# A change to a kernel

A Trainium2 kernel in Tile. Each change is traced through the code before it is run; then its result is given, and at the end why.

## The inputs

From the reference program:

~~~python
D_MODEL = 1024
BATCH = 1
SEQ = 1024
DEPTH = 2
N_EVEN = (DEPTH + 1) // 2
N_ODD = DEPTH // 2
HG_HEADS = 4
HG_DK = 128
HG_DV = 128
HG_WIDTH = HG_HEADS * HG_DK
HG_CHUNK = 32
CV_CH = D_MODEL - HG_HEADS * HG_DV
CV_K = 31
IN_COLS = 4 * HG_WIDTH + 2 * CV_CH
POOL_WINDOWS = (2, 4, 8, 16)
POOL_GROUPS = len(POOL_WINDOWS)
POOL_CH = D_MODEL // POOL_GROUPS
MEM_LEN = 256
XA_HEADS = 4
XA_DH = D_MODEL // XA_HEADS
D_FF = -(-(8 * D_MODEL) // (3 * 256)) * 256
ALPHA = (2 * DEPTH) ** 0.25
BETA = (8 * DEPTH) ** -0.25
LN_EPS = 1e-5
RMS_EPS = 1e-6
kernel_name = "hgrn2_conformer_pool_hybrid_deepnorm"
_drawn_inputs = setup_inputs
def setup_inputs(seed: int = 0) -> dict:
    key = jax.random.key(seed)
    ks = jax.random.split(key, 32)
    f32 = jnp.float32
    nrm = lambda k, shape, scale: jax.random.normal(k, shape, f32) * scale
    gain = lambda k, shape: 1.0 + 0.02 * jax.random.normal(k, shape, f32)
    bias = lambda k, shape: 0.02 * jax.random.normal(k, shape, f32)
    d = D_MODEL
    return {
        "x": jax.random.normal(ks[0], (BATCH, SEQ, d), f32),
        "mem": jax.random.normal(ks[1], (BATCH, MEM_LEN, d), f32),
        "lb_param": nrm(ks[2], (DEPTH + 1, HG_WIDTH), 0.1),
        "mem_ln_g": gain(ks[3], (d,)),
        "mem_ln_b": bias(ks[4], (d,)),
        "ab_w_in": nrm(ks[5], (N_EVEN, d, IN_COLS), d ** -0.5),
        "hg_norm_g": gain(ks[6], (N_EVEN, HG_HEADS * HG_DV)),
        "cv_w": nrm(ks[7], (N_EVEN, CV_K, 1, CV_CH), CV_K ** -0.5),
        "cv_b": bias(ks[8], (N_EVEN, CV_CH)),
        "cv_ln_g": gain(ks[9], (N_EVEN, CV_CH)),
        "cv_ln_b": bias(ks[10], (N_EVEN, CV_CH)),
        "ab_w_out": nrm(ks[11], (N_EVEN, d, d), BETA * d ** -0.5),
        "pool_w": nrm(ks[12], (N_ODD, POOL_GROUPS, POOL_CH, POOL_CH), BETA * POOL_CH ** -0.5),
        "pool_scale": gain(ks[13], (N_ODD, d)),
        "ln_mix_g": gain(ks[14], (DEPTH, d)),
        "ln_mix_b": bias(ks[15], (DEPTH, d)),
        "xa_wq": nrm(ks[16], (DEPTH, d, d), d ** -0.5),
        "xa_wk": nrm(ks[17], (DEPTH, d, d), d ** -0.5),
        "xa_wv": nrm(ks[18], (DEPTH, d, d), d ** -0.5),
        "xa_wo": nrm(ks[19], (DEPTH, d, d), BETA * d ** -0.5),
        "ln_xa_g": gain(ks[20], (DEPTH, d)),
        "ln_xa_b": bias(ks[21], (DEPTH, d)),
        "ffn_wg": nrm(ks[22], (DEPTH, d, D_FF), d ** -0.5),
        "ffn_wu": nrm(ks[23], (DEPTH, d, D_FF), d ** -0.5),
        "ffn_wd": nrm(ks[24], (DEPTH, D_FF, d), BETA * D_FF ** -0.5),
        "ln_ffn_g": gain(ks[25], (DEPTH, d)),
        "ln_ffn_b": bias(ks[26], (DEPTH, d)),
    }
def setup_inputs(seed=0):
    import zlib
    import numpy as np
    out = dict(_drawn_inputs(seed))
    spreads = {}
    factors = {'lb_param': 6.198,
     'mem_ln_g': 8.0,
     'mem_ln_b': 5.569,
     'hg_norm_g': 8.0,
     'cv_b': 8.0,
     'cv_ln_g': 8.0,
     'cv_ln_b': 8.0,
     'pool_scale': 8.0}
    for name, (base, spread) in spreads.items():
        noise = np.random.default_rng([zlib.crc32(name.encode()), seed]).standard_normal(out[name].shape)
        drawn = base * np.exp(spread * noise) if base else spread * noise
        out[name] = __import__('jax').numpy.asarray(drawn.astype(out[name].dtype))
    for name, factor in factors.items():
        out[name] = (out[name] * factor).astype(out[name].dtype)
    return out
~~~

## The kernel

This version passes the check below. Parts that the changes do not touch are left out, as marked.

~~~python
from contextlib import ExitStack
import concourse.bass as bass
import concourse.tile as tile
from concourse import mybir
from concourse._compat import with_exitstack
F32 = mybir.dt.float32
F32R = mybir.dt.float32r
BF16 = mybir.dt.bfloat16
U32 = mybir.dt.uint32
AF = mybir.ActivationFunctionType
ALU = mybir.AluOpType
AX = mybir.AxisListType
P = 128
S = 1024
D = 1024
DC = D // P
NT = S // P
FF = 2816
NFF = FF // P
HF = NFF // 2
MEM = 256
HEADS = 4
CH = 32
CVK = 31
DEPTH = 2
ALPHA = (2 * DEPTH) ** 0.25
LN_EPS = 1e-5
RMS_EPS = 1e-6
SM_SCALE = (D // HEADS) ** -0.5
POOL_WINDOWS = (2, 4, 8, 16)
ORDER_A = (1, 2, 5, 6, 3, 7, 4)
ORDER_D = (1, 5, 6, 3, 7, 4, 2)
ORDER_P = (1, 2, 6, 5, 7, 3, 4)
CHAIN = {1: 1, 6: 1, 7: 1, 4: 1, 5: 5, 3: 5, 2: 2}
ENDS = (4, 3, 2)
DOWN_A = {1: 0, 2: 1, 4: 2, 5: 3, 6: 4, 7: 5, 3: 6}
DOWN_B = {1: (0, 0), 5: (0, 1), 6: (1, 1), 4: (1, 0)}
AFFINE = {(1, 2): ((0, "vector"), (4, "gpsimd")), (1, 3): ((1, "vector"),), (1, 4): ((2, "vector"), (5, "gpsimd")),
          (1, 5): ((3, "vector"),), (5, 1): ((6, "gpsimd"),), (5, 3): ((7, "vector"),)}
C_LB = 0
C_HG = C_LB + 12
C_CVW = C_HG + 4
C_CVB = C_CVW + 4 * CVK
C_CLG = C_CVB + 4
C_CLB = C_CLG + 4
C_XG = C_CLB + 4
C_XB = C_XG + 8 * DEPTH
C_END = C_XB + 8 * DEPTH
K_ID = 0
K_CAUSAL = K_ID + P
K_CHUNK = K_CAUSAL + P
K_PREV = K_CHUNK + 4
K_BAND = K_PREV + 4 * 16
K_END = K_BAND + 4 * 2 * P
class Weights:
    def __init__(self, k):
        self.k = k
        self.items = []
        self.pos = self.loaded = self.split = 0
        self.split_ahead = 1
        self.lo_engine = ("vector",)
    def add(self, src, shape, scale=None, raw=False, page=False):
        self.items.append(dict(src=src, shape=shape, scale=scale, keep=raw or page, page=page))
    def load(self, parts=None):
        k, it = self.k, self.items[self.loaded]
        if it["page"]:
            it["raw"] = k.page(f"wp{self.loaded}", it["shape"])
        else:
            it["raw"] = k.raw.tile([P] + it["shape"], F32, tag="raw", name=f"raw{self.loaded}")
        if parts is None:
            k.nc.sync.dma_start(it["raw"], it["src"])
        else:
            for c in parts:
                k.nc.sync.dma_start(it["raw"][:, c, :], it["src"][:, c, :])
        self.loaded += 1
        return it["raw"]
    def parts(self):
        k, it, n = self.k, self.items[self.split], self.split
        it.pop("raw")
        it["hi"] = k.page(f"wh{n}", it["shape"], F32R)
        it["lo"] = k.page(f"wl{n}", it["shape"], F32R)
        self.split += 1
        return it["hi"], it["lo"]
    def split_next(self):
        k, it, n = self.k, self.items[self.split], self.split
        if it["keep"]:
            self.split += 1
            return
        raw = it.pop("raw")
        if it["scale"] is not None:
            r4 = raw.rearrange("p (g u) c -> p g u c", u=2)
            k.nc.vector.tensor_tensor(r4, r4, it["scale"](), op=ALU.mult)
        hi = k.page(f"wh{n}", it["shape"], F32R)
        lo = k.page(f"wl{n}", it["shape"], F32R)
        k.nc.scalar.copy(hi, raw)
        eng = getattr(k.nc, self.lo_engine[n % len(self.lo_engine)])
        eng.tensor_tensor(lo, raw, hi.bitcast(F32), op=ALU.subtract)
        it["hi"], it["lo"] = hi, lo
        self.split += 1
    def ahead(self, n_split, n_dma):
        while self.split < min(len(self.items), self.pos + n_split):
            if self.loaded <= self.split:
                self.load()
            self.split_next()
        while self.loaded < min(len(self.items), self.pos + n_dma):
            self.load()
    def take(self):
        self.ahead(1, 1)
        it = self.items[self.pos]
        self.pos += 1
        self.ahead(self.split_ahead, self.split_ahead + 3)
        return it.pop("raw") if it["keep"] else (it.pop("hi"), it.pop("lo"))
class Kern:
    def __init__(self, ctx, tc, a):
        self.tc, self.nc, self.a = tc, tc.nc, a
        nc = self.nc
        self.pool = ctx.enter_context(tc.tile_pool(name="pages", bufs=a["n_pages"]))
        self.raw = ctx.enter_context(tc.tile_pool(name="rawp", bufs=4))
        dram = ctx.enter_context(tc.tile_pool(name="dram", bufs=1, space=bass.MemoryType.DRAM))
        self.xD = [dram.tile([P, D], F32, name=f"xD{t}") for t in range(NT)]
        self.hD = [dram.tile([7, P, min(2, HF - c), 512], F32, name=f"hD{c}") for c in range(0, HF, 2)]
        self.memT = [dram.tile([P, 4, MEM], F32, name=f"memT{q}") for q in range(2)]
        self.tmp = ctx.enter_context(tc.tile_pool(name="tmp", bufs=4))
        self.small = ctx.enter_context(tc.tile_pool(name="small", bufs=16))
        self.cst = ctx.enter_context(tc.tile_pool(name="cst", bufs=1))
        self.psum = ctx.enter_context(tc.tile_pool(name="psum", bufs=8, space=bass.MemoryType.PSUM))
        self.n = 0
        self.w = Weights(self)
        self.bg = []
        self.bg2 = []
        self.bg3 = []
        self.credit = [0.0, 0.0]
        self.later = []
        self.AT = [None, None]
    def page(self, name, shape, dt=F32):
        self.n += 1
        return self.pool.tile([P] + shape, dt, tag="pg", name=f"{name}_{self.n}")
    def t2(self, name, shape, dt=F32, tag="t2", bufs=4):
        self.n += 1
        return self.tmp.tile([P] + shape, dt, tag=tag, bufs=bufs, name=f"{name}_{self.n}")
    def sm(self, name, n):
        self.n += 1
        return self.small.tile([P, n], F32, tag="sm", name=f"{name}_{self.n}")
    def ps(self, name, shape=(512,)):
        self.n += 1
        return self.psum.tile([P] + list(shape), F32, tag="ps", name=f"{name}_{self.n}")
    @staticmethod
    def _step(q, n):
        while q and n > 0:
            try:
                next(q[0])
                n -= 1
            except StopIteration:
                q.pop(0)
    def pump(self, n=1, n2=1):
        self._step(self.bg3, 1)
        for i, (q, c) in enumerate(((self.bg, n), (self.bg2, n2))):
            self.credit[i] += c
            k = int(self.credit[i])
            self.credit[i] -= k
            self._step(q, k)
    def drain(self):
        while self.bg or self.bg2:
            self.pump()
    def mm3(self, out, lh, ll, rh, rl, start, stop, more=False):
        mm = self.nc.tensor.matmul
        mm(out, ll, rh, start=start, stop=False, skip_group_check=more)
        mm(out, lh, rl, start=False, stop=False, skip_group_check=more)
        mm(out, lh, rh, start=False, stop=stop, skip_group_check=more)
    def split(self, hi, lo, src, lo_engine="vector"):
        self.nc.scalar.copy(hi, src)
        getattr(self.nc, lo_engine).tensor_tensor(lo, src, hi.bitcast(F32), op=ALU.subtract)
    def ln_params(self, g, b, n=D):
        nc = self.nc
        gt, bt = self.page("lng", [n]), self.page("lnb", [n])
        nc.sync.dma_start(gt, g.unsqueeze(0).broadcast_to([P, n]))
        nc.sync.dma_start(bt, b.unsqueeze(0).broadcast_to([P, n]))
        return gt, bt
    def rstd(self, out, var, eps):
        nc = self.nc
        nc.gpsimd.tensor_scalar(out, var, 1.0, eps, op0=ALU.mult, op1=ALU.add)
        nc.gpsimd.tensor_tensor(out, out, self.mhalf, op=ALU.pow)
    def ln_stats(self, parts, eps=LN_EPS):
        nc = self.nc
        st = self.sm("st", 6 * len(parts))
        mv = self.sm("mv", 3)
        for i, p in enumerate(parts):
            nc.vector.bn_stats(st[:, 6 * i:6 * i + 6], p)
        nc.vector.bn_aggr(mv[:, 0:2], st.rearrange("p (a b) -> p a b", b=6))
        self.rstd(mv[:, 2:3], mv[:, 1:2], eps)
        return mv
    def add_res(self, x, ps, eh, first=True, acc=None):
        sl = x[:, eh * 512:eh * 512 + 512]
        acc = None if acc is None else acc[:, eh:eh + 1]
        if first or acc is not None:
            self.nc.vector.scalar_tensor_tensor(sl, sl, ALPHA if first else 1.0, ps, op0=ALU.mult, op1=ALU.add, accum_out=acc)
        else:
            self.nc.vector.tensor_tensor(sl, sl, ps, op=ALU.add)
    def ln_a(self, x, st):
        nc = self.nc
        nc.vector.tensor_scalar(st[:, 2:3], st[:, 0:1], st[:, 1:2], -1.0 / D, op0=ALU.add, op1=ALU.mult)
        nc.scalar.activation(self.sq, x, AF.Square, bias=st[:, 2:3], accum_out=st[:, 3:4])
        nc.gpsimd.tensor_scalar(st[:, 3:4], st[:, 3:4], 1.0 / D, LN_EPS, op0=ALU.mult, op1=ALU.add)
        nc.gpsimd.tensor_tensor(st[:, 4:5], st[:, 3:4], self.mhalf, op=ALU.pow)
    def ln_b(self, x, st, gb):
        nc = self.nc
        nc.vector.scalar_tensor_tensor(x, x, st[:, 2:3], gb[0], op0=ALU.add, op1=ALU.mult)
        nc.vector.scalar_tensor_tensor(x, x, st[:, 4:5], gb[1], op0=ALU.mult, op1=ALU.add)
    def ln_n(self, x, st):
        nc = self.nc
        nc.gpsimd.tensor_tensor(st[:, 5:6], st[:, 2:3], st[:, 4:5], op=ALU.mult)
        nc.scalar.activation(x, x, AF.Identity, bias=st[:, 5:6], scale=st[:, 4:5])
    def transpose(self, out, x):
        self.nc.tensor.transpose(out, x, self.ident)
    def consts(self):
        nc, a = self.nc, self.a
        self.par = self.cst.tile([P, C_END], F32, name="par")
        nc.sync.dma_start(self.par, a["par"])
        self.kc = self.cst.tile([P, K_BAND], F32, name="kc")
        nc.sync.dma_start(self.kc, a["consts"][:, 0:K_BAND])
        self.ident = self.kc[:, K_ID:K_ID + P]
        self.causal = self.kc[:, K_CAUSAL:K_CAUSAL + P].bitcast(U32)
        self.prev = self.kc[:, K_PREV:K_PREV + 64].rearrange("p (a b) -> p a b", b=16)
        self.chmask = self.kc[:, K_CHUNK:K_CHUNK + 4]
        self.mhalf_t = self.cst.tile([P, 1], F32, name="mhalf_t")
        nc.gpsimd.memset(self.mhalf_t, -0.5)
        self.mhalf = self.mhalf_t[:, 0:1]
        self.sq = self.cst.tile([P, D], BF16, name="sq")
    def lower_bound(self):
        nc = self.nc
        lbp = self.par[:, C_LB:C_LB + 12]
        lbt = self.cst.tile([P, 32], F32, name="lbt")
# ... lines 233 to 236 left out
        for r in range(3):
            nc.vector.tensor_tensor(e[:, 4 * r:4 * r + 4], lbp[:, 4 * r:4 * r + 4], m, op=ALU.subtract)
        nc.scalar.activation(e, e, AF.Exp)
        nc.vector.tensor_tensor(s, e[:, 0:4], e[:, 4:8], op=ALU.add)
# ... lines 241 to 244 left out
    def load_xT(self):
        self.XH, self.XL = [[], []], [[], []]
        w = self.w
        dma = self.nc.sync.dma_start
        raws = [[self.page("xraw", [2, 512]) for _ in range(4)] for _ in range(2)]
        cuts = (slice(0, 1), slice(1, 2), slice(2, DC))
        r0 = w.load(cuts[:1])
        dma(raws[0][0][:, 0, :], self.a["xT"][0, 0, :, 0, :])
        for c in cuts[1:]:
            dma(r0[:, c, :], w.items[0]["src"][:, c, :])
        dma(raws[0][0][:, 1, :], self.a["xT"][0, 0, :, 1, :])
        for dp in range(1, 4):
# ... lines 257 to 261 left out
        for h in range(2):
            for dp, raw in enumerate(raws[h]):
                hi, lo = self.page("xh", [2, 512], F32R), self.page("xl", [2, 512], F32R)
                if h == 0 and dp == 0:
                    wh, wl = w.parts()
                    self.split(wh[:, cuts[0], :], wl[:, cuts[0], :], r0[:, cuts[0], :])
                    self.split(hi[:, 0, :], lo[:, 0, :], raw[:, 0, :])
                    for c in cuts[1:]:
                        self.split(wh[:, c, :], wl[:, c, :], r0[:, c, :])
                    self.split(hi[:, 1, :], lo[:, 1, :], raw[:, 1, :])
                else:
                    self.split(hi, lo, raw)
                self.XH[h].append(hi)
                self.XL[h].append(lo)
            if h == 0:
                w.split_next()
    def xT_of(self, h, kc):
        return self.XH[h][kc // 2][:, kc % 2, :], self.XL[h][kc // 2][:, kc % 2, :]
    def proj(self, banks, halves=(0, 1), pump=(1.3, 0.6), w=None, ahead=False):
        wh, wl = w or self.w.take()
        for kc in range(DC):
            for h in halves:
                xh, xl = self.xT_of(h, kc)
                self.mm3(banks[h], wh[:, kc, :], wl[:, kc, :], xh, xl, kc == 0, kc == DC - 1)
            self.pump(*pump)
            if ahead and kc in (2, 5):
                self.w.ahead(2 + (kc == 5), 4)
    def conv_taps(self, g, u):
        nc = self.nc
        acc = self.cacc[g] = self.page("cacc", [S])
        w = self.par[:, C_CVW + g * CVK:C_CVW + (g + 1) * CVK]
        nc.vector.tensor_scalar(acc, u, w[:, CVK - 1:CVK], self.par[:, C_CVB + g:C_CVB + g + 1],
                                op0=ALU.mult, op1=ALU.add)
        yield
        for s in range(1, CVK):
            j = CVK - 1 - s
            nc.vector.scalar_tensor_tensor(acc[:, s:], u[:, :S - s], w[:, j:j + 1], acc[:, s:],
                                           op0=ALU.mult, op1=ALU.add)
            yield
    def y_page(self, i, k, c):
        if (i, k, c // 2) not in self.Y:
            self.Y[i, k, c // 2] = self.page("y", [2, 512])
        return self.Y[i, k, c // 2][:, c % 2, :]
    def conv_norm(self):
        nc = self.nc
        live = {}
        for t in range(NT + 2):
            if t < NT:
# ... lines 310 to 314 left out
                yield
                nc.vector.tensor_scalar(live[t], pt, mv[:, 0:1], mv[:, 2:3], op0=ALU.subtract, op1=ALU.mult)
            yield
            if t >= 2:
                un = live.pop(t - 2)
                pb = self.ps("cvb", (4, P))
                for g in range(4):
# ... lines 322 to 348 left out
        nc.scalar.activation(kt, b, AF.Exp, scale=-1.0)
# ... lines 350 to 358 left out
    def hgrn_core(self, h, qt, kt, ke, dec, vf, sg):
# ... lines 360 to 362 left out
        live = {}
# ... lines 364 to 377 left out
        def stage_b(t):
            vk, vm, sc = live[t]
            pd = self.ps("hgd")
            nc.tensor.matmul(pd, vk[:, P:2 * P], vm.rearrange("p a b -> p (a b)"), start=True, stop=True)
            for c in range(4):
                n = 4 * t + c
                if n == S // CH - 1:
                    break
                new = self.ssp.tile([P, P], F32, tag="st", name=f"state{h}_{n}")
                nc.vector.scalar_tensor_tensor(new, sst[n], dec[:, n:n + 1], pd[:, c * P:(c + 1) * P],
                                               op0=ALU.mult, op1=ALU.add)
                sst.append(new)
# ... lines 390 to 403 left out
        def stage_d(t):
            on, po, ss = live[(t, "o")]
            nc.scalar.activation(on, po[:, 0:P], AF.Copy, scale=ss[:, 1:2])
        def stage_e(t):
            on = live.pop((t, "o"))[0]
            i, j = divmod(t, 4)
            if j == 0:
                oT[i] = self.ps("hgt")
            self.transpose(oT[i][:, j * P:(j + 1) * P], on)
            if j == 3:
                sl = slice(i * 512, i * 512 + 512)
                nc.vector.scalar_tensor_tensor(self.y_page(i, 0, h), oT[i], self.par[:, C_HG + h:C_HG + h + 1], sg[:, sl],
                                               op0=ALU.mult, op1=ALU.mult)
                self.y_ready[i] += 1
# ... lines 418 to 432 left out
    def mixer0(self):
# ... lines 434 to 437 left out
        self.ssp = self.ctx0.enter_context(self.tc.tile_pool(name="ssp", bufs=10))
        self.smb = []
        for i in range(3):
            self.smb.append(self.ssp.tile([P, P], F32, tag=f"sc{i}", bufs=1, name=f"sc{i}"))
            nc.gpsimd.memset(self.smb[i], 0.0)
        self.szero = self.ssp.tile([P, P], F32, tag="sz", bufs=1, name="szero")
        nc.gpsimd.memset(self.szero, 0.0)
        self.rmask = self.ssp.tile([P, S], BF16, tag="rm", bufs=1, name="rmask")
# ... lines 446 to 493 left out
    def out_operands(self):
        A, B = {}, {}
        for k in (1, 2):
            B[k] = [self.w.take() for _ in range(2)]
        while self.y_ready[0] < 4:
            self.pump()
        A[1] = [self.Y[0, 0, g] for g in range(2)]
        self.sides = A, B
        self.src = self.operands7(ORDER_A, lambda j, g: A[j][g], lambda j, g: B[j][g], 2)
        self.made = [next(self.src) for _ in range(2)]
    def mixer0_out(self):
# ... lines 505 to 508 left out
        A, B = self.sides
        take2 = lambda: [self.w.take() for _ in range(2)]
        Y = lambda i, k: [self.Y[i, k, g] for g in range(2)]
        def load(t):
            x[t] = self.page("x", [D])
            nc.sync.dma_start(x[t], self.a["x"][t * P:(t + 1) * P, :])
        def add(j, p, b):
            self.add_block(j, b, x[p], x[p + 4], sts[p], sts[p + 4])
            if j == 3:
                self.ln_a(x[p], sts[p])
            if j == 4:
                self.w.ahead(4 + (p + 1) // 2, 7)
                self.ln_a(x[p + 4], sts[p + 4])
                if p > 1:
                    self.ln_b(x[p + 2], sts[p + 2], gb)
        def hook(j, g):
            if j == 1:
                if g == 0:
# ... lines 527 to 557 left out
        self.last = [lambda t=t: self.ln_b(x[t], sts[t], gb) for t in (6, 7)]
# ... lines 559 to 574 left out
        for _ in range(14):
# ... lines 576 to 587 left out
    def mem_load(self):
        self.M = [self.w.take() for _ in range(2)]
# ... lines 590 to 602 left out
    def mem_k(self):
        self.KH, self.KL = [], []
        self.mem_load()
        yield from self.mem_proj(self.KH, self.KL)
    def mem_v(self, load):
        self.VH, self.VL = [], []
        if load:
            self.mem_load()
        yield from self.mem_proj(self.VH, self.VL)
        self.M = None
# ... lines 613 to 633 left out
    def combos_B(self, B, step, eng):
# ... lines 635 to 647 left out
        else:
            for g in range(2):
                tt(B[2][g], B[2][g], B[6][g], op=ALU.subtract)
            B[4] = B[2]
    def down_B(self, eng):
        tt, take = eng.tensor_tensor, self.w.take
        T, T3, B22, B21 = {}, {}, {}, {}
        def get(j, g):
            if j == 1:
                r = T[g] = take()
            elif j == 5:
                T3[g], r = take(), T[g]
                tt(r, T3[g], r, op=ALU.subtract)
            elif j == 7:
                r = T3.pop(g)
                tt(r, B22.pop(g), r, op=ALU.subtract)
            elif j == 6:
                B22[g], r = take(), T[g]
                tt(r, B22[g], r, op=ALU.subtract)
            elif j == 4:
                B21[g], r = take(), T.pop(g)
                tt(r, B21[g], r, op=ALU.subtract)
            elif j == 3:
                r = B22[g]
            else:
                r = B21.pop(g)
            return r
        return get
    def operands7(self, order, fa, fb, ng, fast=()):
        for j in order:
            for g in range(ng):
                r = []
                for f, eng in ((fa, "vector" if (j, g) in fast else "gpsimd"), (fb, "vector")):
                    src = f(j, g)
                    hi, lo = self.page("dh", list(src.shape[1:]), F32R), self.page("dl", list(src.shape[1:]), F32R)
                    self.split(hi, lo, src, eng)
                    r += [hi, lo]
                yield r
    def seven(self, order, made, src, ng, nc, look, add, hook, outer):
        left = 7 * ng
        def mm(bank, o, p, g, j):
            tk = slice(p * P, (p + 1) * P)
            for i in range(o[0].shape[1]):
                c = 2 * g + i
                self.mm3(bank, o[0][:, i, tk], o[1][:, i, tk], o[2][:, i, :], o[3][:, i, :], c == 0 and j == CHAIN[j], c == nc - 1,
                         j != CHAIN[j])
        chains = {}
        for j in order:
            hold = []
            for g in range(ng):
                hook(j, g)
                if g == 0:
                    if j == CHAIN[j]:
                        chains[j] = [self.ps(f"D{j}") for _ in range(4)]
                    banks = chains[CHAIN[j]]
                while len(made) < min(look(j), left):
                    made.append(next(src))
                o = made.pop(0)
                left -= 1
                if j == order[-1] and g >= outer:
                    hold.append((g, o))
                    continue
                for p in range(4):
                    mm(banks[p], o, p, g, j)
                    self.pump()
            for p in range(4):
                for g, o in hold:
                    mm(banks[p], o, p, g, j)
                add(j, p, banks[p])
                if j in ENDS:
                    banks[p] = None
    def add_block(self, j, b, x0, x1, s0, s1):
        x, st, eh, first = {1: (x0, None, 0, True), 2: (x0, s0, 0, False), 6: (x0, None, 1, True), 3: (x0, s0, 1, False),
                            5: (x1, None, 1, True), 7: (x1, s1, 1, False), 4: (x1, s1, 0, True)}[j]
        self.add_res(x, b, eh, first=first, acc=st)
    def blocks_T(self, tiles, layer=None, on_vector=(1, 3, 5, 7)):
# ... lines 724 to 739 left out
    def spill(self, ts):
        for t in ts:
            self.nc.scalar.dma_start(self.xD[t], self.x[t])
    def scores_T(self, h):
        f = self.blocks_T(self.x[4 * h:4 * h + 4])
        self.AT[h] = (f[:2], f[2:])
    def build_A(self):
        nc = self.nc
        KH, KL = self.KH, self.KL
        self.w.split_ahead = 2
        self.w.lo_engine = ("vector",)
        A, B = {}, {}
# ... lines 752 to 789 left out
    def softmax(self, p, pool):
# ... lines 791 to 793 left out
        nc.vector.tensor_scalar(nb, mx, -SM_SCALE, 0.0, op0=ALU.mult, op1=ALU.add)
        yield True
        for h in range(HEADS):
            nc.scalar.activation(p[:, h, :], p[:, h, :], AF.Exp, bias=nb[:, h:h + 1], scale=SM_SCALE, accum_out=sm[:, h:h + 1])
        yield True
        nc.vector.reciprocal(rs, sm)
        if pool:
            nc.gpsimd.tensor_tensor(p, p, rs.unsqueeze(2).broadcast_to([P, HEADS, MEM]), op=ALU.mult)
            return
        for h in range(HEADS):
            nc.vector.tensor_scalar(p[:, h, :], p[:, h, :], rs[:, h:h + 1], None, op0=ALU.mult)
    def softmaxes(self, ts):
        live = []
        todo = [self.softmax(self.Pm[t], t in (1, 2, 3, 4, 5, 6, 7)) for t in ts]
        while todo or live:
            if todo:
                live.append(todo.pop(0))
            for g in reversed(live[:]):
                if next(g, None) is None:
                    live.remove(g)
            yield
    def attn_scores(self):
# ... lines 816 to 818 left out
        A, B = self.sides
        first = self.softmaxes(range(4))
        def half(t, eh):
            if Pm[t] is None:
                Pm[t] = self.page("p", [HEADS, MEM])
            return Pm[t][:, 2 * eh:2 * eh + 2, :].rearrange("p a b -> p (a b)")
        def add(j, p, b):
            q, eh = {1: (p, 0), 2: (p, 0), 6: (p, 1), 3: (p, 1), 5: (p + 4, 1), 7: (p + 4, 1), 4: (p + 4, 0)}[j]
            if j in (2, 3, 7):
                tt(half(q, eh), b, half(q, eh), op=ALU.add)
            else:
                nc.scalar.copy(half(q, eh), b)
        def hook(j, g):
            if j == 6 and g == 0:
                self.combos_B(B, 3, nc.vector)
                self.combos_A(A, 3, nc.gpsimd)
            if j in (7, 4):
                next(first)
            if j == 4 and g == 1:
                self.w.ahead(4, 6)
        self.seven(ORDER_A, self.made, self.src, 2, 4, lambda j: 4 if j in (3, 7) else 3, add, hook, 2)
        next(first)
        self.first = first
    def build_VWo(self):
        nc = self.nc
        VH, VL = self.VH, self.VL
        self.w.split_ahead = 2
        A, B = {}, {}
# ... lines 847 to 850 left out
        for h in range(HEADS):
            if h == 3:
                self.w.split_ahead = 1
            if h % 2 == 0:
                for k in ((1, "12"), (2, 3))[h // 2]:
                    B[k] = [self.page("B", [2, 512]) for _ in range(2)]
            wo = [self.w.take() for _ in range(2)]
            for mc in range(2):
                if h == 0 and mc == 0:
                    next(self.first)
                next(rest, None)
                for n in range(2):
# ... lines 863 to 872 left out
                    else:
                        nc.scalar.copy(b, pv)
                if h == 1 and mc == 0:
                    f = self.blocks_T(view[:4])
                    A.update({1: f[:2], 2: f[2:]})
            if h == 2:
                self.src = self.operands7(ORDER_A, lambda j, g: A[j][g], lambda j, g: B[j][g], 2)
            if h >= 2:
                self.made.append(next(self.src))
            if h >= 2:
                for t in (0, 1) if h == 2 else (2, 3):
                    self.x[t] = self.page("x", [D])
                    nc.sync.dma_start(self.x[t], self.xD[t])
        self.made.append(next(self.src))
        self.combos_B(B, 0, nc.vector)
        f = self.blocks_T(view[4:])
# ... lines 889 to 891 left out
    def attn_out(self, layer):
        nc = self.nc
        x = self.x
        A, B = self.sides
        sts = [self.sm("lst", 6) for _ in range(NT)]
        self.w.lo_engine = ("gpsimd",)
        def add(j, p, b):
            if j == 4 and p == 0:
                self.ffn_first_half(layer)
            self.add_block(j, b, x[p], x[p + 4], sts[p], sts[p + 4])
            if j == 3:
                self.ln_a(x[p], sts[p])
            if j == 4:
                self.ln_a(x[p + 4], sts[p + 4])
                if p:
                    self.ln_n(x[p + 3], sts[p + 3])
        def hook(j, g):
            if j == 1:
                if g == 0:
# ... lines 911 to 916 left out
            if (j, g) in ((2, 1), (5, 0)):
                for t in (4 + 2 * (j == 5), 5 + 2 * (j == 5)):
                    x[t] = self.page("x", [D])
                    nc.sync.dma_start(x[t], self.xD[t])
            if j == 6 and g == 0:
                self.combos_B(B, 3, nc.vector)
# ... lines 923 to 928 left out
            if j == 4:
                self.spill((2 * g, 2 * g + 1))
        self.seven(ORDER_A, self.made, self.src, 2, 4, lambda j: 4 if j in (3, 7) else 3, add, hook, 0)
        self.ln_n(x[-1], sts[-1])
    def block(self, pages):
        r = []
        for p in pages:
            hi, lo = self.page("xh", [2, 512], F32R), self.page("xl", [2, 512], F32R)
            self.split(hi, lo, p)
            r += [(hi[:, j, :], lo[:, j, :]) for j in range(2)]
        return r
    def ffn_first_half(self, layer):
        self.XF = self.blocks_T(self.x[:4], layer, (5, 7))
        self.XB = {1: self.block(self.XF[:2]), 2: self.block(self.XF[2:])}
    def ffn(self, layer):
        nc = self.nc
        tt = nc.vector.tensor_tensor
        X = self.XB
        f0, self.XF = self.XF, None
        def operand(src, lo_engine="vector"):
            pg = self.page("op", [2, 4, P], F32R)
            nc.scalar.copy(pg[:, 0], src)
            getattr(nc, lo_engine).tensor_tensor(pg[:, 1], src, pg[:, 0].bitcast(F32), op=ALU.subtract)
            return [(pg[:, 0, k, :], pg[:, 1, k, :]) for k in range(4)]
        def operands(order, lo_engine="vector"):
            r0, r1 = self.w.take(), self.w.take()
            a11, a12, a21, a22 = r0[:, :4], r0[:, 4:], r1[:, :4], r1[:, 4:]
            s = self.page("s", [2, 4, P])
            s1, s2 = s[:, 0], s[:, 1]
            eng = getattr(nc, lo_engine).tensor_tensor
            done = set()
            def need(n):
                if n in done:
                    return
                done.add(n)
                if n == 1:
                    eng(s1, a21, a22, op=ALU.add)
                elif n == 2:
                    need(1)
                    eng(s2, s1, a11, op=ALU.subtract)
                elif n == 3:
                    need(1)
                    eng(a21, a11, a21, op=ALU.subtract)
                else:
                    need(2)
                    eng(a12, a12, s2, op=ALU.subtract)
            src = {1: a11, 2: a12, 3: a12, 4: a22, 5: s1, 6: s2, 7: a21}
            for j in order:
                if j in (3, 5, 6, 7):
                    need({3: 4, 5: 1, 6: 2, 7: 3}[j])
                yield operand(src[j], lo_engine)
        def product(bank, w, x, first):
            for k in range(4):
                self.mm3(bank, w[k][0], w[k][1], x[k][0], x[k][1], k == 0 and first, k == 3, not first)
        later = self.later
        def store(c, h):
            a11, a21, a12, a22 = h[0][:, 0, :], h[0][:, 1, :], h[1][:, 0, :], h[1][:, 1, :]
            s12, s34 = self.page("s12", [2, 512]), self.page("s34", [2, 512])
            s1, s2, s3, s4 = s12[:, 0, :], s12[:, 1, :], s34[:, 0, :], s34[:, 1, :]
            gp = nc.gpsimd.tensor_tensor
            gp(s1, a21, a22, op=ALU.add)
            gp(s3, a11, a21, op=ALU.subtract)
            gp(s2, s1, a11, op=ALU.subtract)
            gp(s4, a12, s2, op=ALU.subtract)
            dst = self.hD[c // 2][:, :, c % 2, :]
            def put(lo, src):
                return lambda: nc.scalar.dma_start(dst[lo:lo + src.shape[1]].rearrange("s p n -> p s n"), src)
            later.extend([(0, put(0, h[0][:, 0:1, :])), (0, put(1, h[1])), (3, put(3, s12)), (4, put(5, s34))])
        def finish(m, st, i, j, add, bank):
            g = st["g"][i][:, j, :]
            if m % 2 == 0:
                if add is None:
                    nc.scalar.activation(g, bank, AF.Silu)
                else:
                    tt(g, bank, add, op=ALU.add)
                    nc.scalar.activation(g, g, AF.Silu)
            else:
                h = st["h"][i][:, j, :]
                if add is None:
                    tt(h, bank, g, op=ALU.mult)
                else:
                    tt(h, bank, add, op=ALU.add)
                    tt(h, h, g, op=ALU.mult)
                st["n"] += 1
                if st["n"] == 4:
                    store(m // 2, st["h"])
        pair = {}
        def state(m):
            if m % 2 == 0:
                pair["g"] = [self.page("sg", [2, 512]) for _ in range(2)]
                return dict(g=pair["g"])
            return dict(g=pair["g"], h=[self.page("hf", [2, 512]) for _ in range(2)], n=0)
        self.w.split_ahead = 1
        self.w.lo_engine = ("vector",)
        w4 = [self.w.take() for _ in range(2)]
        st = [state(0)]
        st.append(state(1))
        def plain(i, m, j, mid=None):
            b = self.ps("pl")
            w = w4[2 * i + m]
            for kc in range(DC):
                x = (X[1] if kc < 4 else X[2]) if j == 0 else (X[0] if kc < 4 else X[3])
                self.mm3(b, w[0][:, kc, :], w[1][:, kc, :], x[kc % 4][0], x[kc % 4][1], kc == 0, kc == DC - 1)
                if kc == 4 and mid is not None:
                    mid()
            self.emit_later()
            finish(m, st[m], i, j, None, b)
        f1 = []
        plain(0, 0, 0)
        plain(0, 1, 0)
        w4 += [self.w.take() for _ in range(2)]
        self.spill(range(4, NT))
        plain(1, 0, 0, lambda: f1.extend(self.blocks_T(self.x[4:], layer)))
        X[0] = self.block(f1[:2])
        X[3] = self.block(f1[2:])
        plain(1, 1, 0)
        for i in range(2):
            tt(f0[i], f1[i], f0[i], op=ALU.subtract)
        X[5] = self.block(f0[:2])
        plain(0, 0, 1)
        for i in range(2):
            tt(f0[i], f1[2 + i], f0[i], op=ALU.subtract)
        X[6] = self.block(f0[:2])
        plain(0, 1, 1)
        for i in range(2):
            tt(f1[i], f1[2 + i], f1[i], op=ALU.subtract)
        X[7] = self.block(f1[:2])
        plain(1, 0, 1)
        self.w.split_ahead = 0
        order = ORDER_P
        def all_ops():
            for m in range(2, NFF):
                yield from operands(order)
        src = all_ops()
        made = [next(src) for _ in range(3)]
        for i in range(2):
            tt(f0[2 + i], f0[2 + i], f0[i], op=ALU.subtract)
        X[4] = self.block(f0[2:])
        plain(1, 1, 1)
        X.pop(0)
        f0 = f1 = w4 = None
        stream = [(m, j) for m in range(2, NFF) for j in order]
        self.down_ops = self.down_operands()
        self.down_made = []
        banks, u = {}, {}
        for n, (m, j) in enumerate(stream):
            left = len(stream) - n
            while len(made) < min(4, left):
                made.append(next(src))
            if j == 1:
                st = state(m)
            w = made.pop(0)
            if j == CHAIN[j]:
                banks[j] = self.ps(f"P{j}")
            b = banks[CHAIN[j]]
            product(b, w, X[j], j == CHAIN[j])
            if left <= 7:
                X[j] = None
            if left in (3, 1):
                self.down_made.append(next(self.down_ops))
            self.emit_later()
            if j in (1, 6, 5):
                u[j] = self.t2("u", [512])
                nc.scalar.copy(u[j], b)
            elif j == 2:
                finish(m, st, 0, 0, u.pop(1), b)
            elif j == 7:
                finish(m, st, 1, 1, u.pop(5), b)
            elif j == 3:
                finish(m, st, 0, 1, u.pop(6), b)
            else:
                finish(m, st, 1, 0, None, b)
            if j in ENDS:
                banks.pop(CHAIN[j])
            b = None
        self.XB = X = w = None
        pair.clear()
        st = None
        self.ffn_down(layer)
    def emit_later(self):
        run = [f for n, f in self.later if n <= 0]
        self.later[:] = [(n - 1, f) for n, f in self.later if n > 0]
        for f in run:
            f()
    def down_operands(self):
        return self.operands7(ORDER_D, lambda j, g: self.w.take(), self.down_B(self.nc.vector), len(self.hD))
    def ffn_down(self, layer):
        nc = self.nc
        self.w.split_ahead = 0
        self.w.lo_engine = ("gpsimd",)
        x = self.x = [None] * NT
        sts = [self.sm("lst", 5) for _ in range(NT)]
        gb, gx = [], []
        def norm_b(t):
            self.ln_b(x[t], sts[t], gb)
            if layer == DEPTH - 1:
                nc.sync.dma_start(self.a["out"][t * P:(t + 1) * P, :], x[t])
        def add(j, p, b):
            if j == 2 and p:
                norm_b(p - 1)
            self.add_block(j, b, x[p], x[p + 4], sts[p], sts[p + 4])
            if j == 4:
                self.ln_a(x[p + 4], sts[p + 4])
            if j == 2:
                self.ln_a(x[p], sts[p])
                if layer < DEPTH - 1 and p < 2:
                    self.w.ahead(2 * p + 2, 2 * p + 4)
        def hook(j, g):
            self.emit_later()
            if j == 1 and g < 4:
                for t in (g, g + 4):
                    x[t] = self.page("x", [D])
                    nc.sync.dma_start(x[t], self.xD[t])
            if j == 1 and g == 0:
                gx.extend(self.ln_params(self.a["ln_xa_g"][layer], self.a["ln_xa_b"][layer]))
            for t, eng in AFFINE.get((j, g), ()):
                eng = getattr(nc, eng)
                eng.tensor_tensor(x[t], x[t], gx[0], op=ALU.mult)
                eng.tensor_tensor(x[t], x[t], gx[1], op=ALU.add)
            if j == 4 and g == 0:
                gb.extend(self.ln_params(self.a["ln_ffn_g"][layer], self.a["ln_ffn_b"][layer]))
            if j == 2 and 1 <= g < 5:
                norm_b(3 + g)
        self.seven(ORDER_D, self.down_made, self.down_ops, len(self.hD), HF, lambda j: 6 if j in (4, 2) else 4, add, hook, 1)
        self.down_ops = self.down_made = None
        self.last = (x[3], sts[3], gb)
        if layer == DEPTH - 1:
            x, st = x[3], sts[3]
            nc.vector.scalar_tensor_tensor(x, x, st[:, 2:3], gb[0], op0=ALU.add, op1=ALU.mult)
            for i, q in enumerate((nc.scalar, nc.sync)):
                sl = slice(i * 512, i * 512 + 512)
                nc.vector.scalar_tensor_tensor(x[:, sl], x[:, sl], st[:, 4:5], gb[1][:, sl], op0=ALU.mult, op1=ALU.add)
                q.dma_start(self.a["out"][3 * P:4 * P, sl], x[:, sl])
    def mixer1(self):
        nc = self.nc
        pscale = self.pscale = self.page("pscale", [D])
        nc.sync.dma_start(pscale, self.a["pool_scale"].broadcast_to([P, D]))
        self.band = []
        for i in range(2):
            self.band.append(self.page("band", [4, P]))
            nc.sync.dma_start(self.band[i], self.a["consts"][:, K_BAND + i * 512:K_BAND + (i + 1) * 512].rearrange(
                "p (a b) -> p a b", b=P))
        self.w.split_ahead = 2
        for n, _ in enumerate(self.mem_k()):
            if n == 8:
                self.ln_b(*self.last)
        filler = self.mem_v(False)
        gb = self.ln_params(self.a["ln_mix_g"][1], self.a["ln_mix_b"][1])
        pw = [self.w.take() for _ in range(2)]
        def window(t):
            ph, pl = self.page("ph", [8, P], F32R), self.page("pl", [8, P], F32R)
            for q in range(2):
                pt = self.ps("pp", (4, P))
                for j in range(4):
                    c = 4 * q + j
                    g = c // 2
                    cs = slice(c * P, (c + 1) * P)
                    nc.tensor.matmul(pt[:, j, :], self.x[t][:, cs], self.band[0 if t == 0 else 1][:, g, :], start=True, stop=t == 0)
                    if t > 0:
                        nc.tensor.matmul(pt[:, j, 0:16], self.xlast[:, cs], self.prev[:, g, :], start=False, stop=True)
                self.split(ph[:, 4 * q:4 * q + 4, :], pl[:, 4 * q:4 * q + 4, :], pt)
            return ph, pl
        nxt = window(0)
        for t in range(NT):
# ... lines 1193 to 1198 left out
                po = self.ps("py")
# ... lines 1200 to 1215 left out
        self.ln_b(self.x[-1], prev, gb)
    def plan(self):
        a, w = self.a, self.w
        def mem_k(l, extra=None, at=8):
            for q in range(2):
                w.add(self.memT[q], [4, MEM])
            for i in range(8):
                if i == at:
                    extra()
                w.add(a["wk"][l, i], [8, P])
        def wout(eh):
            for kp in range(4):
                w.add(a["w_out"][eh, kp], [2, 512], page=True)
        def mem_v(l):
            for i in range(8):
                w.add(a["wv"][l, i], [8, P])
        def attn(l):
            for i in range(8):
                w.add(a["wqT"][l, i], [8, P])
            for i in range(8):
                w.add(a["xa_wo"][l, i * P:(i + 1) * P, :], [D])
        def ffn(l):
            for c in range(2):
                w.add(a["wg"][l, HF * c], [8, P])
                w.add(a["wu"][l, HF * c], [8, P])
            for m in range(2, NFF):
                for r in range(2):
                    w.add(a["wg" if m % 2 == 0 else "wu"][l, m // 2 + HF * r], [8, P], raw=True)
            for j in ORDER_D:
                for g, h in enumerate(self.hD):
                    w.add(h[DOWN_A[j]], [min(2, HF - 2 * g), 512], raw=True)
                    if j in DOWN_B:
                        r, c = DOWN_B[j]
                        w.add(a["wd"][l, r, c, :, 2 * g:min(2 * g + 2, HF), :], [min(2, HF - 2 * g), 512], page=True)
        for i in range(24):
            w.add(a["w_in"][i], [8, P])
        mem_k(0, lambda: wout(0), 7)
        wout(1)
        for q in range(2):
            w.add(self.memT[q], [4, MEM])
        mem_v(0)
        attn(0)
        ffn(0)
        mem_k(1)
        for i in range(2):
            w.add(a["pool_w"][i], [4, 256], (lambda i: lambda: self.pscale[:, i * 512:(i + 1) * 512].rearrange(
                "p (g c) -> p g c", c=256).unsqueeze(2).broadcast_to([P, 2, 2, 256]))(i))
        mem_v(1)
        attn(1)
        ffn(1)
    def build(self):
        a = self.a
        stop = a.get("stop", 99)
        self.plan()
        with ExitStack() as c0:
            self.ctx0 = c0
            self.mixer0()
            self._step(self.bg2, 1000)
            self.bg2.append(self.conv_norm())
            for n, _ in enumerate(self.mem_k()):
                if n == 0:
# ... lines 1277 to 1280 left out
            self.mixer0_out()
        for n, _ in enumerate(self.mem_v(True)):
            if n in (2, 4, 6):
                self.spill((n - 2, n - 1))
            if n in (10, 16):
                self.last.pop(0)()
            if n == 20:
                self.scores_T(0)
# ... lines 1289 to 1291 left out
        for l in range(DEPTH):
# ... lines 1293 to 1302 left out
            self.dump(4, self.x)
    def dump(self, i, tiles, lo=None):
        if "dbg" in self.a:
            for j, t in enumerate(tiles):
                s = t.rearrange("p a b -> p (a b)") if len(t.shape) == 3 else t
                if lo is not None:
                    q = self.page("dbg", [D])
                    self.nc.vector.tensor_tensor(q, t.bitcast(F32), lo[j].bitcast(F32), op=ALU.add)
                    s = q
                self.nc.sync.dma_start(self.a["dbg"][i, j], s)
@with_exitstack
def trunk_kernel(ctx: ExitStack, tc: tile.TileContext, **a):
    a.setdefault("n_pages", 44)
    ctx.enter_context(tc.manual_schedule())
    Kern(ctx, tc, a).build()
def layout(inp):
    import numpy as np
    f = {k: np.asarray(v) for k, v in inp.items()}
    def cols(w):
        l, d, n = w.shape
        return w.reshape(l, d // P, P, n // P, P).transpose(0, 3, 2, 1, 4)
    def ch(v, r):
        return v.reshape(r, 4, P).transpose(2, 0, 1).reshape(P, r * 4)
    order = []
    for g in range(4):
# ... lines 1328 to 1336 left out
    same = (i[:, None] // CH == i[None, :] // CH) & (i[:, None] <= i[None, :])
# ... lines 1338 to 1346 left out
    wq = f["xa_wq"].reshape(DEPTH, 8, P, 8, P).transpose(0, 1, 4, 3, 2)
    out = dict(
        x=f["x"][0],
        xT=f["x"][0].reshape(2, 512, 4, 2, P).transpose(0, 2, 4, 3, 1),
# ... lines 1351 to 1354 left out
        pool_scale=f["pool_scale"], wqT=wq, wk=cols(f["xa_wk"]), wv=cols(f["xa_wv"]), xa_wo=f["xa_wo"],
        wg=cols(f["ffn_wg"]), wu=cols(f["ffn_wu"]), wd=f["ffn_wd"].reshape(DEPTH, 2, HF, P, 2, 512).transpose(0, 1, 4, 3, 2, 5),
        ln_mix_g=f["ln_mix_g"], ln_mix_b=f["ln_mix_b"], ln_xa_g=f["ln_xa_g"], ln_xa_b=f["ln_xa_b"],
        ln_ffn_g=f["ln_ffn_g"], ln_ffn_b=f["ln_ffn_b"],
    )
    return {k: np.ascontiguousarray(v) for k, v in out.items()}
def kernel(**inputs):
    import concourse.bacc as bacc
    from concourse.bass_utils import run_bass_kernel_spmd
    nc = bacc.Bacc("TRN2", target_bir_lowering=False, num_devices=1, dynamic_dma_scratch_size=1024)
    arrays = layout(inputs)
    aps = {k: nc.dram_tensor(f"in_{k}", v.shape, mybir.dt.from_np(v.dtype), kind="ExternalInput").ap() for k, v in arrays.items()}
    aps["out"] = nc.dram_tensor("out_x", (S, D), F32, kind="ExternalOutput").ap()
    with tile.TileContext(nc) as tc:
        trunk_kernel(tc, **aps)
    r = run_bass_kernel_spmd(nc, [{f"in_{k}": v for k, v in arrays.items()}], core_ids=[0])
    return r.results[0]["out_x"].reshape(1, S, D)
~~~

## The check

Each version is built for the chip and then run in the instruction-level simulator with its race detector on. The run must end, and the outputs must be finite and agree with the reference within bounds. A version can fail by a data race, a semaphore race, a deadlock, NaN or inf, wrong values, a read of memory that it has not written, or a refusal by the build. The simulator fills memory that was never written with NaN and refuses most reads of bytes that still belong to an earlier tile. Tile gives a tile its slot at its first write; tiles of one tag take their slots in the order in which the code first writes them, while other ready work may be reordered; a deadlock over slots is found when the kernel is built. The race detector takes semaphore waits and drains, with what follows from them, as order. Queue order serves between TensorE's matmuls and transposes, except in the row-tile case below; on another engine it does not order a compute instruction's write after an earlier compute instruction's read, whatever the distance. It also counts as data races, when nothing orders them, two engines on one PSUM bank and 32-partition quadrant, reads included; two matmuls from different row tiles of one tiling mode into one bank and quadrant; and two Pool instructions in which different Q7 cores both read or both write the same 16 partitions, the cores being counted from each operand's start partition. A wait on an engine's compute instruction covers its earlier compute instructions. Most reads of SBUF or PSUM bytes last written under another tensor's name are refused, padding included.

## Change 1, to the kernel above

~~~diff
--- before.py
+++ after.py
@@ -59,16 +59,16 @@
         self.pos = self.loaded = self.split = 0
         self.split_ahead = 1
         self.lo_engine = ("vector",)
-    def add(self, src, shape, scale=None, raw=False, page=False):
-        self.items.append(dict(src=src, shape=shape, scale=scale, keep=raw or page, page=page))
+    def add(self, src, shape, scale=None, raw=False, page=False, dt=F32):
+        self.items.append(dict(src=src, shape=shape, scale=scale, keep=raw or page, page=page, dt=dt))
     def load(self, parts=None):
         k, it = self.k, self.items[self.loaded]
         if it["page"]:
-            it["raw"] = k.page(f"wp{self.loaded}", it["shape"])
+            it["raw"] = k.page(f"wp{self.loaded}", it["shape"], it["dt"])
         else:
-            it["raw"] = k.raw.tile([P] + it["shape"], F32, tag="raw", name=f"raw{self.loaded}")
+            it["raw"] = k.raw.tile([P] + it["shape"], it["dt"], tag="raw", name=f"raw{self.loaded}")
         if parts is None:
-            k.nc.sync.dma_start(it["raw"], it["src"])
+            k.nc.sync.dma_start(it["raw"].bitcast(F32), it["src"])
         else:
             for c in parts:
                 k.nc.sync.dma_start(it["raw"][:, c, :], it["src"][:, c, :])
@@ -118,7 +118,7 @@
         self.raw = ctx.enter_context(tc.tile_pool(name="rawp", bufs=4))
         dram = ctx.enter_context(tc.tile_pool(name="dram", bufs=1, space=bass.MemoryType.DRAM))
         self.xD = [dram.tile([P, D], F32, name=f"xD{t}") for t in range(NT)]
-        self.hD = [dram.tile([7, P, min(2, HF - c), 512], F32, name=f"hD{c}") for c in range(0, HF, 2)]
+        self.hD = [dram.tile([2, 7, P, min(2, HF - c), 512], F32, name=f"hD{c}") for c in range(0, HF, 2)]
         self.memT = [dram.tile([P, 4, MEM], F32, name=f"memT{q}") for q in range(2)]
         self.tmp = ctx.enter_context(tc.tile_pool(name="tmp", bufs=4))
         self.small = ctx.enter_context(tc.tile_pool(name="small", bufs=16))
@@ -986,14 +986,32 @@
             s12, s34 = self.page("s12", [2, 512]), self.page("s34", [2, 512])
             s1, s2, s3, s4 = s12[:, 0, :], s12[:, 1, :], s34[:, 0, :], s34[:, 1, :]
             gp = nc.gpsimd.tensor_tensor
+            dst = self.hD[c // 2][:, :, :, c % 2, :]
+            last = c == HF - 1
+            part = {}
+            def split(k, src):
+                part[k] = self.page("sh", [2, 512], F32R)
+                nc.scalar.copy(part[k], src)
+                gp(src.bitcast(F32R), src, part[k].bitcast(F32), op=ALU.subtract)
+            def split11():
+                nc.scalar.copy(a21.bitcast(F32R), a11)
+                gp(a11.bitcast(F32R), a11, a21, op=ALU.subtract)
+            def put(to, src):
+                nc.scalar.dma_start(to.rearrange("s p n -> p s n"), src.bitcast(F32))
+            def put2(k, lo, src):
+                put(dst[1, lo:lo + 2], part.pop(k))
+                later.append((2, lambda: put(dst[0, lo:lo + 2], src)))
             gp(s1, a21, a22, op=ALU.add)
             gp(s3, a11, a21, op=ALU.subtract)
             gp(s2, s1, a11, op=ALU.subtract)
+            if last:
+                split11()
             gp(s4, a12, s2, op=ALU.subtract)
-            dst = self.hD[c // 2][:, :, c % 2, :]
-            def put(lo, src):
-                return lambda: nc.scalar.dma_start(dst[lo:lo + src.shape[1]].rearrange("s p n -> p s n"), src)
-            later.extend([(0, put(0, h[0][:, 0:1, :])), (0, put(1, h[1])), (3, put(3, s12)), (4, put(5, s34))])
+            n = (0, 1, 0, 1, 1, 2, 2) if last else (0, 1, 1, 2, 3, 3, 4)
+            for at, f in zip(n, (lambda: split(1, h[1]), lambda: put2(1, 1, h[1]),
+                                 lambda: (last or split11(), later.append((0 if last else 3, lambda: put(dst[:, 0], h[0])))),
+                                 lambda: split(3, s12), lambda: split(5, s34), lambda: put2(3, 3, s12), lambda: put2(5, 5, s34))):
+                later.append((at, f))
         def finish(m, st, i, j, add, bank):
             g = st["g"][i][:, j, :]
             if m % 2 == 0:
@@ -1111,7 +1129,14 @@
         for f in run:
             f()
     def down_operands(self):
-        return self.operands7(ORDER_D, lambda j, g: self.w.take(), self.down_B(self.nc.vector), len(self.hD))
+        fb = self.down_B(self.nc.vector)
+        for j in ORDER_D:
+            for g in range(len(self.hD)):
+                r = [self.w.take() for _ in range(2)]
+                src = fb(j, g)
+                r += [self.page("dh", list(src.shape[1:]), F32R), self.page("dl", list(src.shape[1:]), F32R)]
+                self.split(r[2], r[3], src)
+                yield r
     def ffn_down(self, layer):
         nc = self.nc
         self.w.split_ahead = 0
@@ -1149,7 +1174,7 @@
                 gb.extend(self.ln_params(self.a["ln_ffn_g"][layer], self.a["ln_ffn_b"][layer]))
             if j == 2 and 1 <= g < 5:
                 norm_b(3 + g)
-        self.seven(ORDER_D, self.down_made, self.down_ops, len(self.hD), HF, lambda j: 6 if j in (4, 2) else 4, add, hook, 1)
+        self.seven(ORDER_D, self.down_made, self.down_ops, len(self.hD), HF, lambda j: 3 if j in (3, 7) else 4, add, hook, 1)
         self.down_ops = self.down_made = None
         self.last = (x[3], sts[3], gb)
         if layer == DEPTH - 1:
@@ -1243,7 +1268,8 @@
                     w.add(a["wg" if m % 2 == 0 else "wu"][l, m // 2 + HF * r], [8, P], raw=True)
             for j in ORDER_D:
                 for g, h in enumerate(self.hD):
-                    w.add(h[DOWN_A[j]], [min(2, HF - 2 * g), 512], raw=True)
+                    for part in (1, 0):
+                        w.add(h[part, DOWN_A[j]], [min(2, HF - 2 * g), 512], page=True, dt=F32R)
                     if j in DOWN_B:
                         r, c = DOWN_B[j]
                         w.add(a["wd"][l, r, c, :, 2 * g:min(2 * g + 2, HF), :], [min(2, HF - 2 * g), 512], page=True)
~~~

### Trace

1. The diff, in order.
   - `Weights.add` takes `dt`. `load` allocates with `it["dt"]`, and the whole-tile DMA writes through `.bitcast(F32)`. Tags are `pg` and `raw`.
   - Each `hD` tile gains a leading dim of 2.
   - `store` now splits h and its sums into high and low F32R parts (`sh` pages, in place on `h`, `s12`, `s34`). Puts are staged through `later`.
   - `down_operands` takes two loaded parts and splits only the B side.
   - Look-ahead in `ffn_down` becomes 3 for j in (3, 7), else 4.
   - `plan` adds two page items per (j, g), part 1 and then part 0.

2. Part order. `split11` does `nc.scalar.copy(a21.bitcast(F32R), a11)` and then subtracts into `a11`. So `h[0][:,0]` is low and `h[0][:,1]` is high. `put(dst[:, 0], h[0])` sends them to part 0 and part 1 at index 0. `put2` sends `sh` to part 1 and the in-place remainder to part 0. The plan loads `(1, 0)`, so `r` is high, low, as `mm` expects. This agrees.

3. Does `split11` destroy `a21` or `a11` too early? `s1` reads a21 and a22, `s3` reads a11 and a21, and `s2` reads a11. All three precede `if last: split11()`. `s4` reads only a12 and s2. On ordinary chunks `split11` runs one emission later. `split(1, h[1])` destroys a12 and a22 after s4. These cross-engine accesses name the same tiles, so Tile orders them. Closed.

4. Indices and shapes. `dst` is [2,7,P,512]. `dst[1, lo:lo+2]` is [2,P,512] and rearranges to [P,2,512], matching `sh`. lo=1 gives a12 and a22, 3 gives s1 and s2, 5 gives s3 and s4. `DOWN_A` asks 1→0, 2→1, 4→2, 5→3, 6→4, 7→5, 3→6, which agrees. Loaded `h[part, idx]` is [P, min(2, ..), 512], matching the item shape. The sixth `hD` has width 1 and c=10 uses index 0.

5. Does `emit_later` lose entries that callbacks append? It assigns `self.later[:]` before running `f()`, and `later` is the same list, so they survive. Ordinary chunk: split 1 at E1; high put 1 and split11 at E2; split 3 at E3; split 5 and high put 3 at E4; high put 5 and low put 1 at E5; put 11 at E6; low puts 3 and 5 at E7 and E8. Chunks are 14 emissions apart. The seven delays pair with seven callbacks.

6. Is a part loaded before it is written? The last store runs at stream step n=139. E1 is `hook(1,0)`, which splits h[1] and queues put 11. E2 is `hook(1,1)`, which issues put 11 before the `made` loop. Down items 0-2 are loaded by n=130, and items 0 and 1 read `hD[0]`. Items up to 14 (`hD[4]`, stored at n=125) load in the g=0 trip. Items 15 and 16, `hD[5]` index 0, load in the g=1 trip after E2. The low put of indices 3 and 4 is E6, that is `hook(1,5)`; the first `hD[5]` read of index 3 is for (5,5), which `look` reaches later. Index 6 and the rest are later still. DRAM tile dependencies order each load after its put.

7. In-place work. `gp(src.bitcast(F32R), src, part...)` covers the same partitions and elements with equal widths, and GpSimd touches only SBUF. Each low put follows the subtract through the tile dependency.

8. Operand legality. The load DMA is F32 to F32, so it does not cast; the Trainium skill's DMA page says an F32R destination would need SWDGE. The matmul reads the tile as F32R, and the bytes came from F32R writes by ScalarE and GpSimd, so the values are already rounded. Whether the builder demands an F32R producer next to the matmul is not settled by any printed line. The partial-load branch is used only for item 0, which is F32.

9. Page slots in the stream (44). X holds 28. At E4 add 4 operands, 1 `sg`, 2 `hf`, 2 sums and 2 `sh`: 39. At n=130, with three down items prefetched: 28+4+3+1+2+2+1 = 41. After n=133 each used X frees 4. No pressure here.

10. Page slots in the down product. At (6,2) with look 4: T 6, T3 6, B22 6 and x 8 make 26. Four operands of four pages are 16. Three prefetched parts, (3,0) high, (3,0) low and (3,1) high, now lie in `pg`. The sum is 45, one above 44; with the A side in `raw` it was 42. Does this close a cycle?

11. The blocked first write is `dl` of (6,5). Slots are held by the operand of (6,2), among others. Its matmuls need only pages already written and chain-1 banks already read by add(1), which is earlier on VectorE. They depend neither on the blocked write nor on anything behind it on VectorE, ScalarE or the sync queue. As ready work on TensorE they can run and free four pages. The same holds at (6,3) and in j=3, where look is 3. So look-ahead waits but no dependency closes. Only a builder that takes the written order across engines rigidly would refuse this.

12. Later trips: in j=7 T3 and B22 shrink, and in j=4 T shrinks while B21 grows. At (4,0): T 2, B21 4, x 8, gb 2, operands 16, prefetch 3, which is 35. The next layer's rewriting of `hD` names the same tiles, so its puts wait for the old loads.

13. Numerics: the low part is rounded to F32R exactly as `operands7` did, and the three products are the same.

14. Weighing: values, indices and load-before-store order all close. The riskiest new access is the (6,5) operand pages against the 45-page demand; the independent matmuls of (6,2) close it. The second is the DMA-filled F32R operand: the F32 bitcast on both sides closes only the question of a cast, and step 8's doubt stays. A pass is forecast, with slot deadlock as the main remaining danger.

Verdict before the run: it passes the check (chance of passing: 66 in 100).

### Result

The version passed the check.

## Why change 1 passed

A near version deadlocked:

~~~text
DeadlockException: Deadlock detected!
Tile raw218_10789 (needed by I-10790, InstDMACopy from kernel.py::71) is waiting for a slot of tag 'raw' of pool 'rawp' (bufs=4); all of that tag's slots are held by raw210_10648, raw212_10681, raw214_10713, raw216_10745.
If the tiles on a line above must be live at the same time, raise bufs= for their tag or give some of them another tag.
  line 1394, in kernel: with tile.TileContext(nc) as tc:
~~~

From that version to this one:

~~~diff
--- before.py
+++ after.py
@@ -1008,5 +1008,5 @@
                 split11()
             gp(s4, a12, s2, op=ALU.subtract)
-            n = (0, 1, 1, 1, 1, 2, 2) if last else (0, 1, 1, 2, 3, 3, 4)
+            n = (0, 1, 0, 1, 1, 2, 2) if last else (0, 1, 1, 2, 3, 3, 4)
             for at, f in zip(n, (lambda: split(1, h[1]), lambda: put2(1, 1, h[1]),
                                  lambda: (last or split11(), later.append((0 if last else 3, lambda: put(dst[:, 0], h[0])))),
@@ -1175,5 +1175,5 @@
             if j == 2 and 1 <= g < 5:
                 norm_b(3 + g)
-        self.seven(ORDER_D, self.down_made, self.down_ops, len(self.hD), HF, lambda j: 4, add, hook, 1)
+        self.seven(ORDER_D, self.down_made, self.down_ops, len(self.hD), HF, lambda j: 3 if j in (3, 7) else 4, add, hook, 1)
         self.down_ops = self.down_made = None
         self.last = (x[3], sts[3], gb)
@@ -1269,6 +1269,6 @@
             for j in ORDER_D:
                 for g, h in enumerate(self.hD):
-                    for page in (False, True):
-                        w.add(h[int(not page), DOWN_A[j]], [min(2, HF - 2 * g), 512], raw=True, page=page, dt=F32R)
+                    for part in (1, 0):
+                        w.add(h[part, DOWN_A[j]], [min(2, HF - 2 * g), 512], page=True, dt=F32R)
                     if j in DOWN_B:
                         r, c = DOWN_B[j]
~~~

The place where the near version deadlocked is the last product, j = 2. `seven` is called with `outer` 1, and `if j == order[-1] and g >= outer:` holds groups 1 to 5. Their matmuls then run with p outside g, so group 1 stays live until p = 3, after group 5 is used at p = 0. Five A operands must therefore be live together.

The passing line is `w.add(h[part, DOWN_A[j]], ..., page=True, dt=F32R)` for both parts. At (2,5) the `pg` tag holds 20 operand pages, 8 `x` and 2 `gb`: 30 of 44.

The near version put the high part in `raw`, which has `bufs=4`. By the plan, (2,0) to (2,5) were its raw items 208, 210, 212, 214, 216 and 218. The message says exactly this: raw218, group 5, waits while raw210 to raw216, groups 1 to 4, hold every slot. Group 1 is freed only after a matmul that needs raw218.

The slot rule comes from the message and the check; the five live groups come from the code. The changed look-ahead and delays do not alter those five. Whether they were needed alone is not run.

On a chip. No chip run of this version is shown, and a pass in the simulator leaves that open.

The trace in hindsight. The forecast was right. Steps 10 and 11 decided it. They recount correctly: 26 + 16 + 3 = 45 pages wanted at (6,2), with independent matmuls of that group able to free four. The pass agrees, though no run isolates that place.

The trace never tested `hold` at j = 2. Step 12 stops at (4,0), so the place where the near version deadlocked stayed open.

Steps 5 and 6 (delays, load after put) also recount correctly.

The result settles step 8's doubt about a DMA-filled F32R operand for this build. No left-out line was used.

To carry over. When matmul operands are loaded straight into the tiles that the matmuls read, count how many groups the last, held product keeps live at once, and compare that with the slots of the tag they are loaded into.
